# A change to a kernel

A Trainium2 kernel in Tile. Each change is traced through the code before it is run; then its result is given, and at the end why.

## The inputs

From the reference program:

~~~python
D_MODEL = 1024
BATCH = 1
SEQ = 2048
DEPTH = 1
DEC_BATCH = 8
DEC_SEQ = 16
PAST_LEN = 128
CHUNK = 64
GDN_HEADS = 4
GDN_HEAD_DIM = 128
GDN_WIDTH = GDN_HEADS * GDN_HEAD_DIM
SC_WIDTH = D_MODEL - GDN_WIDTH
GDN_CONV = 4
SC_CONV = 3
D_FF = -(-8 * D_MODEL // (3 * 256)) * 256
EPS = 1e-6
OFF_QKV = 3 * GDN_WIDTH
OFF_Z = OFF_QKV + GDN_WIDTH
OFF_B = OFF_Z + GDN_HEADS
OFF_A = OFF_B + GDN_HEADS
OFF_SB = OFF_A + SC_WIDTH
OFF_SC = OFF_SB + SC_WIDTH
IN_DIM = OFF_SC + SC_WIDTH
kernel_name = 'hybrid_gdn_shortconv_stream_step'
_drawn_inputs = setup_inputs
def setup_inputs(seed: int = 0) -> dict:
    key = jax.random.key(seed)
    ks = jax.random.split(key, 24)
    f32 = jnp.float32
    def nrm(k, shape, scale):
        return jax.random.normal(k, shape, f32) * scale
    def gain(k, shape):
        return 1.0 + 0.02 * jax.random.normal(k, shape, f32)
    dt = jnp.exp(jax.random.uniform(ks[9], (DEPTH, GDN_HEADS), f32, np.log(1e-3), np.log(1e-1)))
    return {
        'x_prompt': nrm(ks[0], (BATCH, SEQ, D_MODEL), 1.0),
        'x_sample': nrm(ks[1], (DEC_BATCH, DEC_SEQ, D_MODEL), 1.0),
        'cache_gdn_conv': nrm(ks[2], (DEPTH, DEC_BATCH, GDN_CONV - 1, 3 * GDN_WIDTH), 1.0),
        'state_gdn': nrm(ks[3], (DEPTH, DEC_BATCH, GDN_HEADS, GDN_HEAD_DIM, GDN_HEAD_DIM), 0.05),
        'cache_sc_conv': nrm(ks[4], (DEPTH, DEC_BATCH, SC_CONV - 1, SC_WIDTH), 1.0),
        'norm_mix_pre': gain(ks[5], (DEPTH, D_MODEL)),
        'w_in': nrm(ks[6], (DEPTH, D_MODEL, IN_DIM), D_MODEL ** -0.5),
        'conv_qkv_w': nrm(ks[7], (DEPTH, GDN_CONV, 3 * GDN_WIDTH), GDN_CONV ** -0.5),
        'a_log': jnp.log(jax.random.uniform(ks[8], (DEPTH, GDN_HEADS), f32, 1.0, 16.0)),
        'dt_bias': dt + jnp.log(-jnp.expm1(-dt)),
        'gdn_norm_w': gain(ks[10], (DEPTH, GDN_HEAD_DIM)),
        'conv_sc_w': nrm(ks[11], (DEPTH, SC_CONV, SC_WIDTH), SC_CONV ** -0.5),
        'w_o': nrm(ks[12], (DEPTH, D_MODEL, D_MODEL), D_MODEL ** -0.5),
        'norm_mix_post': gain(ks[13], (DEPTH, D_MODEL)),
        'norm_ffn_pre': gain(ks[14], (DEPTH, D_MODEL)),
        'w_gate': nrm(ks[15], (DEPTH, D_MODEL, D_FF), D_MODEL ** -0.5),
        'w_up': nrm(ks[16], (DEPTH, D_MODEL, D_FF), D_MODEL ** -0.5),
        'w_down': nrm(ks[17], (DEPTH, D_FF, D_MODEL), D_FF ** -0.5),
        'norm_ffn_post': gain(ks[18], (DEPTH, D_MODEL)),
    }
def setup_inputs(seed=0):
    import zlib
    import numpy as np
    out = dict(_drawn_inputs(seed))
    spreads = {}
    factors = {'gdn_norm_w': 5.744, 'norm_mix_post': 3.327, 'norm_ffn_pre': 3.429, 'norm_ffn_post': 5.037}
    for name, (base, spread) in spreads.items():
        noise = np.random.default_rng([zlib.crc32(name.encode()), seed]).standard_normal(out[name].shape)
        drawn = base * np.exp(spread * noise) if base else spread * noise
        out[name] = __import__('jax').numpy.asarray(drawn.astype(out[name].dtype))
    for name, factor in factors.items():
        out[name] = (out[name] * factor).astype(out[name].dtype)
    return out
~~~

## The kernel

This version passes the check below. Parts that the changes do not touch are left out, as marked.

~~~python
from contextlib import ExitStack
import numpy as np
import concourse.bass as bass
import concourse.tile as tile
from concourse import mybir
from concourse._compat import with_exitstack
F32 = mybir.dt.float32
F32R = mybir.dt.float32r
BF16 = mybir.dt.bfloat16
AF = mybir.ActivationFunctionType
ALU = mybir.AluOpType
PSUM = bass.MemoryType.PSUM
DRAM = bass.MemoryType.DRAM
P = 128
D = 1024
KD = D // P
# ... lines 17 to 19 left out
NT = 17
# ... lines 21 to 23 left out
EPS = 1e-6
NEG = -1.0e30
GROUPS = [[0, 1, 2, 3], [4, 5, 6, 7], [8, 9, 10], [11, 12, 16], [13, 14, 15]]
PLACE = {t: (gi, i) for gi, g in enumerate(GROUPS) for i, t in enumerate(g)}
MAXT = max(len(g) for g in GROUPS)
W1 = MAXT * P
WF = max(W1, 2 * P + NS * (LS + 3))
# ... lines 31 to 36 left out
PLAN = {0: (13, 19, 21, 25, 31, 34, 38, 51, (66, 68, 70), 75),
# ... lines 38 to 47 left out
NR, NKV, NACC = 3, 2, 3
# ... lines 49 to 59 left out
FCHUNKS = [range(0, 4), range(4, 8), range(8, 12), range(12, 16), range(16, 22)]
# ... lines 61 to 103 left out
):
    nc = tc.nc
    V, A, G, T = nc.vector, nc.scalar, nc.gpsimd, nc.tensor
    const = ctx.enter_context(tc.tile_pool(name="const", bufs=1))
# ... lines 108 to 126 left out
    neghalf = const.tile([P, 4 * MAXT], F32, name="neghalf")
    V.memset(neghalf, -0.5)
    def rstd(small, ss, n, scale, eps, tag):
        m = small.tile([P, n], F32, tag=tag[0] + "m", name=tag + "m")
        V.tensor_scalar(out=m, in0=ss, scalar1=scale, scalar2=eps, op0=ALU.mult, op1=ALU.add)
        r = small.tile([P, n], F32, tag=tag + "r", name=tag + "r")
        G.tensor_tensor(out=r, in0=m, in1=neghalf[:, :n], op=ALU.pow)
        return r
# ... lines 135 to 140 left out
    with ExitStack() as ph:
        psd = ps_p.enter_context(tc.tile_pool(name="psd", bufs=NPD, space=PSUM))
        pst = ps_p.enter_context(tc.tile_pool(name="pst", bufs=NPT, space=PSUM))
        gp = ph.enter_context(tc.tile_pool(name="gdn", bufs=1))
        wk = ph.enter_context(tc.tile_pool(name="wk", bufs=1))
        small = ph.enter_context(tc.tile_pool(name="small", bufs=2))
# ... lines 147 to 158 left out
        half = gp.tile([P, 4 * MAXT], F32, name="half")
# ... lines 160 to 169 left out
        cp = inner.enter_context(tc.tile_pool(name="cp", bufs=2))
# ... lines 171 to 206 left out
        def x_rows_load(tiles, i, nx):
            if not i:
                nx["ss"] = small.tile([P, 2 * MAXT], F32, tag="xss", name="xss")
                nx["hi"], nx["lo"], nx["xk"] = [], [], []
            nx["xt"] = []
            for q in range(2):
                xt = cp.tile([P, W1], F32, tag="x", name="xt")
# ... lines 214 to 216 left out
        def x_rows(i, nx):
            for q, xt in enumerate(nx["xt"]):
                acc = nx["ss"][:, q * MAXT + i:q * MAXT + i + 1]
                with tc.issue_after(mark["A"].ins):
                    A.activation(xt, xt, AF.Square, accum_out=acc)
        def x_factors(tiles, nx):
            n = len(tiles)
            ss = nx["ss"]
# ... lines 225 to 258 left out
                mark["rest"] = V.tensor_tensor(out=wl[:, c], in0=wr[:, c], in1=wh[:, c].bitcast(F32), op=ALU.subtract)
# ... lines 260 to 286 left out
        def flush(ins=None):
# ... lines 288 to 292 left out
        def conv_qkv(tiles, ci, ps, dst, rb):
# ... lines 294 to 297 left out
            acc = cp.tile([P, WF], F32, tag="acc", name="acc", bufs=NACC)
# ... lines 299 to 314 left out
            mark["V"] = taps(acc[:, :f], lambda d: R[:, d:d + f], w, 4)
            def silu():
                mark["A"] = A.activation(dst[:, :pc], acc[:, :pc], AF.Silu)
                if npr < n:
                    A.activation(sl(dst[:, pc:c]), segments(acc, pc, 0, 3 + LS)[:, :, 3:], AF.Silu)
            held_silu.append(silu)
            if rb is not None:
# ... lines 322 to 327 left out
        def sumsq(ps, n, ss, h):
            sq = cp.tile([P, W1], F32, tag="cs", name="sq")
            A.activation(sq[:, :n * P], ps[:, :n * P], AF.Square)
            V.tensor_reduce(out=ss[:, :4 * n].rearrange("p (t h) -> p h t", h=H)[:, h], in_=sq[:, :n * P].rearrange("p (t d) -> p t d", d=P),
                            axis=AX.X, op=ALU.add)
        def sm(nm, w=4 * MAXT):
            return small.tile([P, w], F32, tag=nm, name=nm)
        def finish_block(j, ps, g):
# ... lines 336 to 339 left out
            if kind == "k":
                o = gp.tile([P, W1], F32, tag="kT", name="kT", bufs=H)
                conv_qkv(tiles, 4 + h, ps, o, rb)
                g["kT"].append(o)
# ... lines 344 to 348 left out
            if kind == "q":
                o = gp.tile([P, W1], F32, tag="qT", name="qT", bufs=H)
                conv_qkv(tiles, h, ps, o, rb)
                g["qT"].append(o)
# ... lines 353 to 356 left out
            if kind == "v":
                raw = cp.tile([P, W1], F32, tag="vraw", name="vraw", bufs=NKV)
                conv_qkv(tiles, 8 + h, ps, raw, rb)
                def later():
                    _, t3 = turned(raw, n)
                    for i in range(n):
                        A.activation(g["vt"][:, h, i], t3[:, i], AF.Copy, scale=g["rt"][:, 4 * i + h:4 * i + h + 1])
                return later
            if kind == "z":
                src = ps[:, :c]
                if rb is not None:
# ... lines 368 to 373 left out
            if kind == "C":
                g["cs"] = cs = cp.tile([P, W1], F32, tag="cs", name="cs")
                if rb is None:
# ... lines 377 to 379 left out
            if kind == "H":
                cs = g["cs"]
                g["acc"] = acc = cp.tile([P, WF], F32, tag="acc", name="acc", bufs=NACC)
                u = cp.tile([P, 3 + WF], F32, tag="R", name="u", bufs=NR)
                f = pc
                G.tensor_copy(u[:, 0:2], shist[:, h, :])
                V.tensor_mul(u[:, 2:2 + pc], cs[:, :pc], ps[:, :pc])
                G.tensor_copy(shist[:, h, :], u[:, pc:pc + 2])
# ... lines 388 to 393 left out
                mark["A"] = A.activation(acc[:, :f], u[:, 2:2 + f], AF.Copy, scale=w[:, 2:3])
                mark["V"] = taps(acc[:, :f], lambda d: u[:, d:d + f], w, 3)
            if kind == "B":
                acc = g["acc"]
                last = h == 3 and g["gi"] + 1 == len(GROUPS)
                yo = wk.tile([P, W1], F32, tag="ye", name="yo") if last else cp.tile([P, W1], F32, tag="cs", name="yo")
                V.tensor_mul(yo[:, :pc], acc[:, :pc], ps[:, :pc])
                if pc < c:
                    V.tensor_mul(v(yo), segments(acc, pc, 0, 2 + LS)[:, :, 2:], v(ps))
                if rb is not None:
                    V.tensor_mul(yo[:, :c], yo[:, :c], rb[:, :c])
                if last:
                    last_stores.append((mixs[g["gi"]][:, h, :], yo[:, :c]))
                else:
                    nc.scalar.dma_start(out=mixs[g["gi"]][:, h, :], in_=yo[:, :c])
        def gate_matmuls(hi, lo, n, ks=range(KD), ps=None):
            ps = ps or bank()
            for k in ks:
                for v in (hi, lo):
                    T.matmul(ps[:16, :n * P], wba[:, k, :], v[k][:, :n * P], start=(k == 0 and v is hi), stop=(k == KD - 1 and v is lo))
            return ps
        def gate_parts(nx, n):
# ... lines 416 to 422 left out
            A.activation(bsb[:, :c], ps[:, :c], AF.Identity, scale=gsct[:, 0:1], bias=gbia[:, 0:1])
            nx["bsb"] = bsb
        def gate_products(g, ps):
# ... lines 426 to 429 left out
            A.activation(bsb[:, :c], src, AF.Identity, scale=gsct[:16, 0:1], bias=gbia[:16, 0:1])
            g["bsb"] = bsb
        def gate_rates(g):
            n, bsb = g["n"], g["bsb"]
            ps = bank()
            w = 16 if g["rb"] is not None else P
# ... lines 436 to 445 left out
            else:
                V.tensor_reduce(out=y3, in_=ps[:, :P * n].rearrange("p (t q c) -> p t c q", q=4, c=32)[:, :, 0:8], axis=AX.X, op=ALU.add)
            V.tensor_scalar_max(mx[:, :m], yv[:, :m], 0.0)
            V.scalar_tensor_tensor(ab[:, :m], yv[:, :m], -1.0, yv[:, :m], op0=ALU.mult, op1=ALU.max)
            A.activation(e[:, :m], ab[:, :m], AF.Exp, scale=-1.0)
            V.tensor_scalar_add(u[:, :m], e[:, :m], 1.0)
            A.activation(l[:, :m], u[:, :m], AF.Ln)
            V.scalar_tensor_tensor(cr[:, :m], u[:, :m], -1.0, e[:, :m], op0=ALU.add, op1=ALU.subtract)
# ... lines 454 to 462 left out
        def gate_sums(g):
# ... lines 464 to 480 left out
            with tc.issue_after(A.activation(tl[:, :m], tl[:, :m], AF.Exp).ins):
# ... lines 482 to 487 left out
                A.activation(sb[:, :m].rearrange("p (t h) -> p t h", h=H), g["sp3"][:, :n, 0:4], AF.Exp, scale=-1.0)
# ... lines 489 to 502 left out
        def decay_mask(g, i):
            dt, nG, t = g["dt"], g["nG"], g["tiles"][i]
            with tc.issue_after(mark["V"].ins):
                for h in range(H):
                    V.scalar_tensor_tensor(dt[:, i, h, :], dt[:, i, h, :], nG[:, 4 * i + h:4 * i + h + 1],
                                           neg_s if t == SAMPLE else neg_p, op0=ALU.add, op1=ALU.add)
            if i + 1 == g["n"]:
                A.activation(dt[:, :i + 1], dt[:, :i + 1], AF.Exp)
        def decay_scale(g, i):
            dt = g["dt"][:, i]
            V.tensor_mul(dt, dt, bc(g["c2"][:, 4 * i:4 * i + 4]))
        def key_norms(g):
            m = 4 * g["n"]
            ssk, c2, rt = g["ssk"], sm("c2"), sm("rt")
            V.tensor_scalar_add(ssk[:, :m], ssk[:, :m], EPS)
            G.tensor_tensor(out=rt[:, :m], in0=ssk[:, :m], in1=half[:, :m], op=ALU.pow)
            V.reciprocal(c2[:, :m], ssk[:, :m])
            V.tensor_mul(c2[:, :m], c2[:, :m], g["beta"][:, :m])
            V.tensor_mul(g["tl"][:, :m], g["tl"][:, :m], c2[:, :m])
            g.update(c2=c2, rt=rt)
        def pair_keys(g, i):
            c = slice(i * P, (i + 1) * P)
# ... lines 525 to 528 left out
        def pair_queries(g, i):
            c = slice(i * P, (i + 1) * P)
# ... lines 531 to 534 left out
        def solve_load(g):
# ... lines 536 to 538 left out
            with tc.issue_after(wloads[-1].ins):
                nc.sync.dma_start(out=Ts, in_=half_eye)
            pk = wk.tile([P, H, P], F32, tag="kl", name="pk").rearrange("p h c -> p (h c)").rearrange("p (i x) -> p i x", i=32)
            if n < MAXT:
                G.memset(pk, 0.0)
            if g["npr"] < n:
                G.memset(U[:, g["npr"]], 0.0)
            for b in range(4):
                r = slice(32 * b, 32 * b + 32)
# ... lines 548 to 566 left out
        def level_a(g):
            n, npr, ud, td = g["n"], g["npr"], g["ud"], g["td"]
            ps = bank()
            for i in range(npr):
                for h in range(H):
                    q = (4 * i + h) * 32
                    for b in (0, 64):
                        r1, r2 = slice(b, b + 32), slice(b + 32, b + 64)
                        T.matmul(ps[r2, q:q + 32], AU[r1, i, h, r2], td[r1, i, h, :], start=True, stop=True)
# ... lines 576 to 578 left out
            with tc.issue_after(ins.ins):
                for b in range(2):
                    r = slice(32 * b, 32 * b + 32)
                    A.copy(AU[r, :npr, :, r], td[r, :npr])
                for b in range(4):
                    r = slice(32 * b, 32 * b + 32)
                    (V.tensor_copy if g["gi"] else A.copy)(U[r, :n, :, r], ud[r, :n])
            g["xs"] = xs
        def level_b(g):
            npr, ud, xs = g["npr"], g["ud"], g["xs"]
            ps = bank()
            for i in range(npr):
                for h in range(H):
                    q = (4 * i + h) * 32
                    for b in (0, 64):
                        r1, r2 = slice(b, b + 32), slice(b + 32, b + 64)
                        T.matmul(ps[r2, q:q + 32], ud[r2, i, h, :], xs[r2, i, h, 0:32], start=True, stop=True)
                        T.matmul(ps[r1, q:q + 32], xs[r2, i, h, 0:32], ud[r2, i, h, :], start=True, stop=True)
            p4 = lambda r: ps[r, 0:128 * npr].rearrange("p (t h c) -> p t h c", t=npr, h=H)
            for b in (0, 64):
                r1, r2 = slice(b, b + 32), slice(b + 32, b + 64)
                V.tensor_scalar_mul(U[r1, :npr, :, r2], p4(r1), -1.0)
                if b == 0:
                    V.tensor_scalar_mul(AU[r2, :npr, :, r1], p4(r2), -1.0)
            G.memset(AU[0:32, :npr, :, 32:64], 0.0)
        LO, HI = slice(0, 64), slice(64, 128)
# ... lines 605 to 630 left out
        def out_norm(g, i, o):
            sso = small.tile([P, H], F32, tag="sso", name="sso")
            for h in range(H):
                A.activation(junko, o[:, h, :], AF.Square, accum_out=sso[:, h:h + 1])
            e = small.tile([P, H], F32, tag="sqe", name="sqe")
            V.tensor_scalar(out=e, in0=g["ssq"][:, 4 * i:4 * i + 4], scalar1=EPS, scalar2=P * P * EPS, op0=ALU.add, op1=ALU.mult)
            V.tensor_add(e, e, sso)
            f = rstd(small, e, H, 1.0 / P, 0.0, "of")
            for h in range(H):
                A.activation(o[:, h], o[:, h], AF.Copy, scale=f[:, h:h + 1])
        def out_turn(g, i, o):
# ... lines 642 to 645 left out
            V.scalar_tensor_tensor(ot, h4(ps), g_hd, g["sz"][:, :, i * P:(i + 1) * P], op0=ALU.mult, op1=ALU.mult)
            if i + 1 < g["npr"] or g["gi"] + 1 < len(GROUPS):
                nc.scalar.dma_start(out=mixo[g["tiles"][i]], in_=ot)
            else:
                last_stores.append((mixo[g["tiles"][i]], ot))
        def tail_keys(g, i):
            kl = wk.tile([P, H, P], F32, tag="kl", name="kl")
            for h in range(H):
                A.activation(kl[:, h], g["kt"][:, h, i], AF.Copy, scale=g["tl"][:, 4 * i + h:4 * i + h + 1])
            return kl
        def chunk(g, i):
            c = slice(i * P, (i + 1) * P)
# ... lines 658 to 662 left out
            for h in range(H):
                q = 4 * i + h
                V.scalar_tensor_tensor(r[:, h], ps[:, h * P:(h + 1) * P], g["neG"][:, q:q + 1], g["vt"][:, h, i],
                                       op0=ALU.mult, op1=ALU.add)
# ... lines 667 to 670 left out
            for h in range(H):
                A.activation(o[:, h], ps[:, h * P:(h + 1) * P], AF.Copy, scale=g["eG"][:, 4 * i + h:4 * i + h + 1])
# ... lines 673 to 684 left out
            for h in range(H):
                V.scalar_tensor_tensor(Sn[:, h, :], S[:, h, :], g["eL"][:, 4 * i + h:4 * i + h + 1],
                                       ps[:, h * P:(h + 1) * P], op0=ALU.mult, op1=ALU.add)
# ... lines 688 to 697 left out
        def sample_start(g, i):
            kz, qz = (wk.tile([P, 1024], F32, tag=tg, name=nm)[:, :32 * NS] for tg, nm in (("As", "kz"), ("Ts", "qz")))
            pair = small.tile([P, 2], F32, tag="pair", name="pair", bufs=1)
            with tc.issue_after(mark["V"].ins):
                V.tensor_reduce(out=pair, in_=smask.rearrange("p (j e) -> p e j", e=2), axis=AX.X, op=ALU.add)
            G.memset(kz, 0.0)
            G.memset(qz, 0.0)
            kl = AU[:, MAXT - 1]
            G.tensor_tensor(out=kl, in0=g["kt"][:, :, i, :], in1=bc(g["tl"][:, 4 * i:4 * i + 4]), op=ALU.mult)
            smp.update(kz=kz, qz=qz, kl=kl, neG=g["neG"][:, 4 * i:4 * i + 4], r=g["vt"][:, :, MAXT - 1], yt=[q[:, W1 - P:] for q in g["qT"]],
                       o=g["sz"][:, :, W1 - P:], ye=g["dt"][:, MAXT - 1, 0:2], pair=pair)
        def sample_head(g, i, h):
            c = slice(i * P, (i + 1) * P)
# ... lines 711 to 714 left out
            for z, src in ((kz, g["kT"][h]), (qz, g["qT"][h])):
                z2, s2 = (a.rearrange("p (j x) -> p j x", j=NS // 2) for a in (z, src[:, c]))
                for e in range(2):
                    G.tensor_copy(z2[:, :, 48 * e:48 * e + LS], s2[:, :, LS * e:LS * e + LS])
# ... lines 719 to 725 left out
            V.scalar_tensor_tensor(r[:, h, :], ps[:, :P], smp["neG"][:, h:h + 1], g["vt"][:, h, i, :],
                                   op0=ALU.mult, op1=ALU.add)
# ... lines 728 to 737 left out
            V.tensor_mul(ye, yt[h].unsqueeze(1).broadcast_to([P, 2, P]), smp["pair"].unsqueeze(2).broadcast_to([P, 2, P]))
            yield
            pss = [bank(), bank(), obank(), tbank()]
            for j, ps in enumerate(pss):
                r_ = slice(32 * j, 32 * j + 32)
                T.matmul(ps[:, :2 * P], kl[r_, h, :], ye[r_].rearrange("p s v -> p (s v)"), start=True, stop=True)
            for s in range(NS):
                V.scalar_tensor_tensor(st[:, s], st[:, s], g["eLs"][:, NS * h + s:NS * h + s + 1],
                                       pss[s // 2][:, s % 2 * P:s % 2 * P + P], op0=ALU.mult, op1=ALU.add)
# ... lines 747 to 756 left out
        def plan(g, nx, events):
            gi, n, npr = g["gi"], g["n"], g["npr"]
            def at(t, f, *a):
                events.setdefault(t, []).append(lambda: f(*a))
# ... lines 761 to 763 left out
            rates, sums, decay, mask, norms, pairs, load, store, levels, chunks = PLAN[gi]
# ... lines 765 to 768 left out
            for i in range(n):
                at(mask + i, decay_mask, g, i)
                at(pairs + 3 * (i // 2) + i % 2 - 1, decay_scale, g, i)
                at(pairs + 3 * (i // 2), pair_keys, g, i)
# ... lines 773 to 793 left out
            if nx is not None:
# ... lines 795 to 827 left out
        region = ph.enter_context(ExitStack())
# ... lines 829 to 835 left out
        G.memset(idle.bitcast(F32), 0.0)
# ... lines 837 to 839 left out
        for k in range(KD):
            raw = (U if k < 4 else AU)[:, k % 4].rearrange("p h c -> p (h c)")[:, :c]
            nc.sync.dma_start(out=raw, in_=xs0[k])
            raws.append(raw)
# ... lines 844 to 847 left out
        wba_after = mark["rest"]
        for k, raw in enumerate(raws):
            if k % 2:
                sq = cp.tile([P, W1], F32, tag="cs" if k < 4 else "vraw", name="sq", bufs=2 if k < 4 else NKV)
            else:
                sq = xbuf()
                sqs.append(sq)
            with tc.issue_after(mark["cast"].ins), tc.issue_after(mark["rest"].ins):
                if k in (1, 3):
                    V.tensor_mul(sq[:, :c], raw, raw)
                else:
                    A.activation(sq[:, :c], raw, AF.Square)
# ... lines 860 to 879 left out
        G.memset(hist, 0.0)
        G.memset(shist, 0.0)
# ... lines 882 to 884 left out
        G.memset(wbag, 0.0)
        with tc.issue_after(mark["hi"].ins):
            A.copy(wba[:, :, 0:8], wba_r)
            A.activation(nega, vec[:, 141:145], AF.Exp)
        with tc.issue_after(wba_after.ins):
# ... lines 890 to 898 left out
        rx = rstd(small, psn[:, :2 * n].rearrange("p (t c) -> p t c", c=2)[:, :, 0], n, 1.0 / D, EPS, "x")
# ... lines 900 to 904 left out
        G.memset(U, 0.0)
        def constants():
            with tc.issue_after(wloads[-1].ins):
                nc.sync.dma_start(out=masks, in_=consts[:, 256:904])
        events = {9: [constants]}
        def caches():
            with tc.issue_after(wloads[-1].ins):
                nc.sync.dma_start(out=cch, in_=cache_c)
                nc.sync.dma_start(out=sch, in_=cache_s)
        for gi, tiles in enumerate(GROUPS):
            if gi == 1:
                events.setdefault(30, []).append(caches)
# ... lines 917 to 943 left out
            if nx is not None:
# ... lines 945 to 961 left out
        gpost = op.tile([P, D], F32, name="gpost")
        ojunk = op.tile([P, 512], BF16, name="ojunk")
        spare = [op.tile([P, D], F32, tag="hx", name="hx"), op.tile([P, KD, P], F32, tag="ht", name="ht"),
                 oa.tile([P, KD, P], F32, tag="mr", name="mr")]
        wo = {k: [oa.tile([P, D], F32R, name=f"{nm}{k}") for nm in ("woh", "wol")] for k in reversed(range(KD))}
# ... lines 967 to 974 left out
        for k in range(KD):
# ... lines 976 to 981 left out
            else:
                wr = op.tile([P, D], F32, tag="xo", name="wor", bufs=2)
# ... lines 984 to 986 left out
            if k < 2:
                ready_m.append(mix_split(early_m[k]))
# ... lines 989 to 991 left out
        def o_load(t):
# ... lines 993 to 999 left out
            xt = op.tile([P, D], F32, tag="xo", name="xo", bufs=2)
            nc.sync.dma_start(out=xt, in_=x[t])
            return mr, xt
        rows_in, omark = {0: o_load(0)}, {}
        def o_tile(t):
            mr, xt = rows_in.pop(t)
# ... lines 1006 to 1017 left out
            ss = op.tile([P, 4], F32, tag="oss", name="oss", bufs=2)
            for n in range(2):
                A.activation(ojunk, pss[n], AF.Square, accum_out=ss[:, n:n + 1])
            V.tensor_add(ss[:, 0:1], ss[:, 0:1], ss[:, 1:2])
            r = rstd(op, ss[:, 0:1], 1, 1.0 / D, EPS, "ox")
            for n in range(2):
                c = slice(n * 512, (n + 1) * 512)
                V.scalar_tensor_tensor(pss[n], pss[n], r, gpost[:, c], op0=ALU.mult, op1=ALU.mult)
                omark["V"] = V.tensor_add(xt[:, c], xt[:, c], pss[n])
            nc.scalar.dma_start(out=x2d[t], in_=xt)
            if t + 1 < NT:
                o_rows(t, xt, ss)
            else:
                omark["last"] = lambda: o_rows(t, xt, ss)
        def o_rows(t, xt, ss):
            for n in range(2):
                omark["A"] = A.activation(ojunk, xt[:, n * 512:(n + 1) * 512], AF.Square, accum_out=ss[:, 2 + n:3 + n])
            V.tensor_add(ss[:, 2:3], ss[:, 2:3], ss[:, 3:4])
            r = rstd(op, ss[:, 2:3], 1, 1.0 / D, EPS, "oy")
            hx = op.tile([P, D], F32, tag="hx", name="hx") if t else spare[0]
            V.tensor_scalar_mul(hx, xt, r)
# ... lines 1039 to 1057 left out
    SUMS = ("sA", "sB", "sC", "sD")
    SUMF = range(12, 20, 2)
    def down_chunk(ch):
        c = len(FCHUNKS[ch]) // 2
        def load(q):
            r = []
            for f in (FCHUNKS[ch][2 * q], FCHUNKS[ch][2 * q + 1]):
                t = dr.tile([P, D], F32, tag="dr", name="dr", bufs=4)
                with tc.issue_after(wl[0].ins) if not dring else ExitStack():
# ... lines 1067 to 1069 left out
        def part(i, q):
# ... lines 1071 to 1073 left out
            elif i == 2:
                V.tensor_sub(b12, b22, b12)
            elif i == 3:
                V.tensor_sub(b11, b22, b11)
            elif i == 5:
# ... lines 1079 to 1084 left out
            else:
                pool, b = (dr, NDR) if m < NDR else (da, NDQ) if m < NDR + 2 + NDQ else (dn, NDW - NDR - 2 - NDQ)
                w = pool.tile([P, 2, 512], F32R, tag="dw", name="dw", bufs=b)
                w = [w[:, 0], w[:, 1]]
            with tc.issue_after(cast[0].ins) if cast else ExitStack():
                A.copy(w[0], v)
            e = V if n % 3 == 2 else G
# ... lines 1092 to 1110 left out
    dorder = range(len(FCHUNKS))
    late = ctx.enter_context(ExitStack())
    KH = KD // 2
    PARTS = ("B11", "T3", "T1", "T2", "B21", "T4", "B22")
    HW = max(len(g) for g in FGROUPS) * P // 2
    with ExitStack() as ph:
        ks = ctx.enter_context(tc.tile_pool(name="ks", bufs=1, reuse_waits="tile"))
# ... lines 1118 to 1127 left out
        def ffn_sums(gi, hs, fs, sums=None, ks=range(KH)):
            hw = len(FGROUPS[gi]) * P // 2
            t3, t2 = sums or ([], [])
            for k in ks:
                b11, b12, b21, b22 = blocks(gi, hs, k)
                t3.append(fs.tile([P, HW], F32, tag="t3", name="ft3", bufs=KH)[:, :hw])
                V.tensor_sub(t3[k], b22, b12)
                V.tensor_sub(b12, b12, b11)
                t2.append(fs.tile([P, HW], F32, tag="t2", name="ft2", bufs=KH)[:, :hw])
                V.tensor_sub(t2[k], b22, b12)
            return t3, t2
        def ffn_prep(gi, hs, sums=None, fs=None):
# ... lines 1140 to 1142 left out
            for nm in PARTS:
                for k in range(KH):
                    b11, b12, b21, b22 = blocks(gi, hs, k)
                    if nm == "T3" and not sums:
                        t3.append(ks.tile([P, 512], F32R, tag=SUMS[k], name="ft3").bitcast(F32)[:, :hw])
                        V.tensor_sub(t3[k], b22, b12)
                    elif nm == "T1" and not sums:
                        V.tensor_sub(b12, b12, b11)
                    elif nm == "T2" and not sums:
                        V.tensor_sub(b12, b22, b12)
                    elif nm == "T4":
# ... lines 1154 to 1159 left out
                    X[nm][0].append(h)
                    X[nm][1].append(l)
                yield X
        with tc.tile_pool(name="fs", bufs=1, reuse_waits="tile") as fs:
# ... lines 1164 to 1168 left out
            for i in range(len(PARTS)):
                with tc.issue_after(omark["A"].ins), tc.issue_after(omark["V"].ins):
# ... lines 1171 to 1179 left out
        def gu_weights(gi, f):
            pool = fb if (gi * NF + f) % 2 else fe
            rg = pool.tile([P, D], F32, tag="rg", name="rg")
            ru = pool.tile([P, D], F32, tag="ru", name="ru")
            a11, a12, a21, a22 = rg[:, :512], rg[:, 512:], ru[:, :512], ru[:, 512:]
            e0 = V if gi else G
# ... lines 1186 to 1188 left out
            elif gi:
# ... lines 1190 to 1200 left out
            for i, (v, e) in enumerate(((a11, e0), (s[2], V), (s[0], G), (s[1], V), (a12, e0), (a22, e0), (s[3], V))):
                w = wpair()
                if v is None:
# ... lines 1204 to 1212 left out
        def ffetch(n=7):
            if n == 7 and not forder:
                return
            if not fpend or len(fpend[-1][2]) == 7:
                gi, f = forder.pop(0)
                fpend.append((gi, f, [], gu_weights(gi, f)))
            for _ in range(n):
                fpend[-1][2].append(next(fpend[-1][3]))
        def product(ps, w, b, first):
# ... lines 1222 to 1224 left out
            for k in range(KH):
                c = slice(k * P, (k + 1) * P)
                for ci, (w_, b_) in enumerate(((wh, bh), (wh, bl), (wl, bh))):
                    T.matmul(ps, w_[:, c], b_[k][:, :hw], start=(first and k == 0 and ci == 0),
                             stop=(k == KH - 1 and ci == 2), skip_group_check=not first)
# ... lines 1230 to 1243 left out
        side = ExitStack()
        ffetch(7 - NWE)
        def gate_up(gi, f, X, banks):
# ... lines 1247 to 1252 left out
            b1, b3, b4, b2 = banks
            s1, s7, s5 = ct("m1"), ct("m7"), ct("m5")
            A.copy(s1, b1)
            A.copy(s7, b3)
            ins = A.copy(s5, b4)
            with tc.issue_after(ins.ins):
                while fstores:
                    nc.scalar.dma_start(**fstores.pop(0))
            product(b1, w["A12"], X["B21"], False)
# ... lines 1262 to 1265 left out
            V.tensor_add(u2, s1, b2)
            (V if gi else G).tensor_tensor(out=s7, in0=s7, in1=s5, op=ALU.add)
            sg0 = ct("m5")
            A.activation(sg0, b1, AF.Silu)
            c21, c12 = ct("c21"), ct("c12")
            V.tensor_add(c21, u2, b3)
            (V if gi else G).tensor_tensor(out=s7, in0=s7, in1=u2, op=ALU.add)
# ... lines 1273 to 1275 left out
            q, c = kk // 2, len(FCHUNKS[ch]) // 2
# ... lines 1277 to 1286 left out
            gmark["V"] = V.tensor_mul(v2, s7, c12)
            if n % 2:
                for vi, v in enumerate((v1, v2)):
                    fstores.append(dict(out=lastd[ch][:, kk % 2, q, vi * 64:vi * 64 + 64], in_=v[:, hw - 64:hw]))
            if kk % 2:
# ... lines 1292 to 1296 left out
                for j in range(n // 2):
                    fstores.append(dict(out=partd[gi][ch][j, :, 1:7, q, :], in_=pt[:, :, j * P:(j + 1) * P]))
            else:
                fstores.append(dict(out=partd[gi][ch][:, :, 0, q, :].rearrange("j p c -> p j c"),
# ... lines 1301 to 1305 left out
        for gi in range(len(FGROUPS)):
            if gi:
                *_, hid = ffn_prep(gi, hs, t3)
            for f in range(NF):
                gate_up(gi, f, hid, gu_start(gi, f, hid))
                if (gi, f) == (0, 0):
                    omark["last"]()
# ... lines 1313 to 1316 left out
                if gi + 1 < len(FGROUPS):
                    if 4 <= f < 4 + KD:
                        with tc.issue_after(wl[0].ins):
                            hs.append(next(hload))
                    if f in SUMF:
                        with tc.issue_after(gmark["V"].ins):
                            t3 = ffn_sums(gi + 1, hs, fd, t3 if f > SUMF[0] else None, [SUMF.index(f)])
                elif f == 2:
                    side.close()
                    dr = late.enter_context(tc.tile_pool(name="dr", bufs=1, reuse_waits="tile", side="right"))
                    c = len(FCHUNKS[0]) // 2
                    a = dr.tile([P, 2, c * P], F32, tag="ar0", name="ar0")
                    with tc.issue_after(wl[0].ins):
                        nc.sync.dma_start(out=a, in_=partd[0][0][0, :, 0:2].rearrange("p i q c -> p i (q c)"))
                    first_parts = [dr.tile([P, 2, c * P], F32R, name=f"as0{i}") for i in range(3)]
                elif f == 4:
                    with tc.issue_after(gmark["A"].ins), tc.issue_after(gmark["V"].ins):
# ... lines 1334 to 1336 left out
                    a = dr.tile([P, 2, c * P], F32, tag="ar0", name="ar0")
                    with tc.issue_after(wl[0].ins):
# ... lines 1339 to 1341 left out
                elif f == 7:
                    with tc.issue_after(gmark["A"].ins), tc.issue_after(gmark["V"].ins):
# ... lines 1344 to 1347 left out
                elif 10 <= f < 12 + NDR:
                    with tc.issue_after(gmark["A"].ins), tc.issue_after(gmark["V"].ins):
                        prep_step(1)
    with ExitStack() as ph:
        da = ph.enter_context(tc.tile_pool(name="da", bufs=1, reuse_waits="tile"))
        dn = ph.enter_context(tc.tile_pool(name="dn", bufs=1, reuse_waits="tile"))
        MC = max(len(c) for c in FCHUNKS)
        def acc_add(dst, ps, eng=V):
            return eng.tensor_tensor(out=dst, in0=dst, in1=ps, op=ALU.add)
        def rows(u):
            gi, j = u
            g, hw = FGROUPS[gi][0] * P, len(FGROUPS[gi]) * P // 2
            n = P if j < len(FGROUPS[gi]) // 2 else 64
            return [(g + j * P, n), (g + hw + j * P, n)]
        yr = y.rearrange("t p d -> (t p) d")
        def load_x2(xt, p0, r0, n):
            while n:
                t, o = divmod(r0, P)
                m = min(n, P - o)
                nc.sync.dma_start(out=xt[p0:p0 + m], in_=x2d[t][o:o + m])
                p0, r0, n = p0 + m, r0 + m, n - m
        def split(v, e, first=False):
            n = v.shape[-1]
            a = da.tile([P, 2, MC * P // 2], F32R, tag="as", name="as", bufs=NDA)
            ins = A.copy(a[:, 0, :n], v)
            if first:
                cast[:] = [ins]
            e.tensor_tensor(out=a[:, 1, :n], in0=v, in1=a[:, 0, :n].bitcast(F32), op=ALU.subtract)
            return a
        def load_parts(src, lo, hi, front=False):
            n = src.shape[-2] * P
            a = da.tile([P, 4 * MC * P // 2], F32, tag="ar", name="ar", bufs=3)
            a = a[:, :(hi - lo) * n].rearrange("p (i c) -> p i c", c=n)
            (nc.gpsimd if front else nc.sync).dma_start(out=a, in_=src[:, lo:hi].rearrange("p i q c -> p i (q c)"))
            return [a[:, i] for i in range(hi - lo)]
        def product(ps, ch, a, i, start):
            c = len(FCHUNKS[ch]) // 2
            while (ch, i, c - 1) not in dring:
                prep_step(1)
            for q in range(c):
                w = dring[ch, i, q]
# ... lines 1389 to 1427 stand in the diff
            gi, j = u
            c = len(FCHUNKS[ch]) // 2
            end = ch == len(FCHUNKS) - 1
            src = partd[gi][ch][j]
            duo = pairs.index(u) < 2
            ready = first_parts[:2] if (ch, u) == (0, pairs[0]) else first_parts[2:] if (ch, u) == (0, pairs[1]) else []
            if duo:
                parts = ready + load_parts(src, len(ready), 7 if len(ready) == 2 else 4, not ch)
                yield
            else:
                parts = load_parts(src, 0, 2) + load_parts(src, 2, 4)
            if u == pairs[1] and not ch or u != pairs[1] and ch or not duo:
                parts += load_parts(src, 4, 7)
            if u not in acc:
                acc[u] = dn.tile([P, 4, 512], F32, name=f"acc{gi}_{j}")
            a1, a3, a2, a4 = (acc[u][:, i] for i in range(4))
            b1, b2, b3, b4 = (fbank() for _ in range(4))
            for i, (b, mid, dst) in enumerate(((b1, True, a4), (b2, True, a4), (b3, True, a4), (b4, True, a4),
                                               (b1, False, a1), (b2, False, a2), (b3, False, a3))):
                if i == 3 and len(parts) == 4:
# ... lines 1448 to 1467 stand in the diff
            a1, a2 = load_parts(src, 0, 2)
            if u not in acc:
                acc[u] = [dn.tile([P, 512], F32, name=f"accs{h}") for h in range(2)]
            c1, c2 = acc[u]
            b1, b2 = fbank(), fbank()
            a1, a2 = split(a1, V), split(a2, V)
            product(b1, ch, a1, 0, True)
            product(b2, ch, a1, 1, True)
# ... lines 1476 to 1492 stand in the diff
                gpo = dn.tile([P, D], F32, name="gpo")
                nc.sync.dma_start(out=gpo, in_=rows_[1].partition_broadcast(P))
                junk = dn.tile([P, 512], BF16, name="junkd")
            spare = 0 if end else NDW - 7 * (len(chunk) // 2) + 2
            duo = [down_pair(ch, u, False) for u in pairs[:2]]
            for i in (0, 1, 0, 0, 1, 1) + (0, 1) * 5 if not ch else (0, 1) * 8:
                next(duo[i])
            for d in duo:
                next(d, None)
            cast.clear()
# ... lines 1503 to 1514 stand in the diff
    a["x"] = np.concatenate([f["x_prompt"].reshape(16, P, D), f["x_sample"].reshape(1, P, D)])
    xt = a["x"].reshape(NT * P, D).T.reshape(KD, P, NT * P)
    a["xT"] = np.concatenate([xt[:, :, t * P:(t + 1) * P] for g in GROUPS for t in g], axis=2)
    a["xs0"] = a["xT"][:, :, :len(GROUPS[0]) * P]
    w = f["w_in"][0]
    off = {"q": 0, "k": 512, "v": 1024, "z": 1536, "B": 2056, "C": 2568, "H": 3080}
    order = [("k", h) for h in range(4)] + [("v", h) for h in range(4)] + [("q", h) for h in range(4)]
    order += [("z", h) for h in range(4)]
    for b in range(4):
        order += [("C", b), ("H", b), ("B", b)]
    a["w_in"] = np.stack([w[:, off[c] + P * b:off[c] + P * (b + 1)].reshape(KD, P, P).transpose(1, 0, 2) for c, b in order])
    w_ba = w[:, 2048:2056].reshape(KD, P, 8).transpose(1, 0, 2)
    a["w_o"] = f["w_o"][0].reshape(KD, P, D)
    gu = np.stack([f["w_gate"][0], f["w_up"][0]])
    a["w_gu"] = gu.reshape(2, KD, P, NF, P).transpose(3, 0, 2, 1, 4)
    a["w_dn"] = f["w_down"][0].reshape(NF, P, D)
    conv_w = f["conv_qkv_w"][0].reshape(4, 12, P).transpose(2, 1, 0)
    sc_w = f["conv_sc_w"][0].reshape(3, 4, P).transpose(2, 1, 0)
    gates = np.zeros((P, 6), np.float32)
    gates[:, 0:4] = f["a_log"].reshape(1, 4)
    gates[:, 4] = ([-1.0] * 4 + [1.0] * 4) * 16
    gates[4:8, 5] = f["dt_bias"].reshape(4)
    a["cache_c"] = f["cache_gdn_conv"][0].reshape(NS, 3, 12, P).transpose(3, 2, 0, 1)
    a["cache_s"] = f["cache_sc_conv"][0].reshape(NS, 2, 4, P).transpose(3, 2, 0, 1)
    a["state"] = f["state_gdn"][0]
    a["vecs"] = np.concatenate([f["norm_mix_pre"][0].reshape(KD, P).T, f["norm_ffn_pre"][0].reshape(KD, P).T,
                                f["gdn_norm_w"][0].reshape(1, P).T, conv_w.reshape(P, 48), sc_w.reshape(P, 12),
                                w_ba.reshape(P, 64), gates], axis=1)
    a["rows"] = np.concatenate([f["norm_mix_post"], f["norm_ffn_post"]])
    a["consts"] = shape_constants()
    return {k: np.ascontiguousarray(v) for k, v in a.items()}
_OUTS = [("y", (NT, P, D)), ("conv_p", (P, 12, 3)), ("sc_p", (P, 4, 2)), ("state_p", (P, H, P)),
         ("conv_s", (P, 12, NS, 3)), ("sc_s", (P, 4, NS, 2)), ("state_s", (NS, H, P, P))]
def kernel(**inputs):
# ... lines 1549 to 1552 left out
    for name, a in pack(inputs).items():
        arrays[f"in_{name}"] = a
        args.append(nc.dram_tensor(f"in_{name}", a.shape, mybir.dt.from_np(a.dtype), kind="ExternalInput").ap())
    for name, shape in _OUTS:
        args.append(nc.dram_tensor(f"out_{name}", shape, F32, kind="ExternalOutput").ap())
# ... lines 1558 to 1561 left out
    return (
        o["y"][:16].reshape(1, 2048, D),
        o["y"][16].reshape(8, 16, D),
# ... lines 1565 to 1571 left out
~~~

## The check

Each version is built for the chip and then run in the instruction-level simulator with its race detector on. The run must end, and the outputs must be finite and agree with the reference within bounds. A version can fail by a data race, a semaphore race, a deadlock, NaN or inf, wrong values, a read of memory that it has not written, or a refusal by the build. The simulator fills memory that was never written with NaN and refuses most reads of bytes that still belong to an earlier tile. Tile gives a tile its slot at its first write; tiles of one tag take their slots in the order in which the code first writes them, while other ready work may be reordered; a deadlock over slots is found when the kernel is built.

## Change 1, to the kernel above

~~~diff
--- before.py
+++ after.py
@@ -1389,39 +1389,28 @@
                 for ci, (x_, y_) in enumerate(((0, 0), (0, 1), (1, 0))):
                     T.matmul(ps, a[:, x_, q * P:(q + 1) * P], w[y_], start=(start and q == 0 and ci == 0),
                              stop=(q == c - 1 and ci == 2), skip_group_check=True)
-        def finish(v, places, tail=False, hold=False):
-            m = dr.tile([P, D], F32, tag="dr", name="xm", bufs=4).rearrange("p (h c) -> p h c", h=2) if tail else None
-            m = [m[:, h] for h in range(2)] if tail else v
+        def finish(v, places, first=0, apart=False):
+            m = dr.tile([P, D], F32, tag="dr", name="xm", bufs=4).rearrange("p (h c) -> p h c", h=2) if apart else None
+            m = [m[:, h] for h in range(2)] if apart else v
             xt = dr.tile([P, D], F32, tag="dr", name="xr", bufs=4)
             for p0, (r0, n) in places:
                 load_x2(xt, p0, r0, n)
             ss = dn.tile([P, 2], F32, tag="ss2", name="fss2", bufs=2)
-            for h in range(2):
-                A.activation(junk, v[h], AF.Square, accum_out=ss[:, h:h + 1])
-                if tail:
-                    ins = V.tensor_mul(m[h], v[h], gpo[:, 512 * h:512 * h + 512])
-            V.tensor_add(ss[:, 0:1], ss[:, 0:1], ss[:, 1:2])
-            r = rstd(dn, ss[:, 0:1], 1, 1.0 / D, EPS, "f3" if tail else "f4" if held_rows else "f2")
-            if not tail:
-                for h in range(2):
-                    ins = V.tensor_mul(v[h], v[h], gpo[:, 512 * h:512 * h + 512])
-            def rest(h, ins=None):
-                c = slice(512 * h, 512 * h + 512)
-                with tc.issue_after(ins.ins) if ins else ExitStack():
-                    ins = V.scalar_tensor_tensor(xt[:, c], m[h], r, xt[:, c], op0=ALU.mult, op1=ALU.add)
-                for p0, (r0, n) in places:
-                    (nc.scalar if (tail or hold) and not h else nc.sync).dma_start(out=yr[r0:r0 + n, c], in_=xt[p0:p0 + n, c])
-                return ins
-            if hold:
-                held_rows.append(rest)
-                return
-            if tail:
-                ins = held_rows[0](0, ins)
-            for h in range(2):
-                ins = rest(h, ins if tail else None)
-            if tail:
-                for q, h in ((0, 1), (1, 0), (1, 1)):
-                    ins = held_rows[q](h, ins)
+            r = dn.tile([P, 1], F32, tag="fr", name="fr", bufs=2)
+            def half(h):
+                A.activation(junk, v[h], AF.Square, scale=D ** -0.5, accum_out=ss[:, h:h + 1])
+                if h == first:
+                    V.tensor_scalar_add(ss[:, h:h + 1], ss[:, h:h + 1], EPS)
+                V.tensor_mul(m[h], v[h], gpo[:, 512 * h:512 * h + 512])
+            def rest():
+                G.tensor_scalar(out=r, in0=ss[:, 1 - first:2 - first], scalar1=ss[:, first:first + 1], scalar2=-0.5,
+                                op0=ALU.add, op1=ALU.pow)
+                for h in (first, 1 - first):
+                    c = slice(512 * h, 512 * h + 512)
+                    V.scalar_tensor_tensor(xt[:, c], m[h], r, xt[:, c], op0=ALU.mult, op1=ALU.add)
+                    for p0, (r0, n) in places:
+                        (nc.scalar if apart and h == first else nc.sync).dma_start(out=yr[r0:r0 + n, c], in_=xt[p0:p0 + n, c])
+            return half, rest
         def evac(dst, ps, ch):
             return A.copy(dst, ps) if ch == 0 else acc_add(dst, ps)
         def down_pair(ch, u, last):
@@ -1448,20 +1437,27 @@
                     parts += load_parts(src, 4, 7)
                 e = V if i in ((0,) if end else (0, 3)) or (duo and not ch and len(ready) < 2) else G
                 product(b, ch, ready[i] if i < len(ready) else split(parts[i], e, duo and not ch), i, mid)
-                if dst is a4 and i:
+                if end and i > 4:
+                    V.tensor_sub(dst, dst, b)
+                elif dst is a4 and i:
                     acc_add(a4, b)
                 else:
                     evac(dst, b, ch)
+                if end and i == 3:
+                    V.tensor_sub(a2, a4, a2)
+                    V.tensor_sub(a3, a4, a3)
+                    r1, r2 = rows(u)
+                    half2, rest2 = finish((a2, a4), [(0, r2)], 1)
+                    half2(1)
+                    half1, rest1 = finish((a1, a3), [(0, r1)], 0, last)
+                if end and i > 3:
+                    (half1, half2, half1)[i - 4](i == 6)
+                    if i > 4:
+                        (rest2, rest1)[i - 5]()
                 if last:
                     prep_step(c)
                 if duo:
                     yield
-            if end:
-                V.tensor_sub(a2, a4, a2)
-                V.tensor_sub(a3, a4, a3)
-                r1, r2 = rows(u)
-                finish((a1, a3), [(0, r1)], hold=last)
-                finish((a2, a4), [(0, r2)], hold=last)
             yield
         def down_single(ch, u):
             src = lastd[ch]
@@ -1476,17 +1472,17 @@
             evac(c2, b1, ch)
             product(b1, ch, a2, 4, False)
             product(b2, ch, a2, 6, False)
-            end = ch == len(FCHUNKS) - 1
-            with tc.high_priority() if end else ExitStack():
-                ins = evac(c1, b1, ch)
-                with tc.issue_after(ins.ins) if end else ExitStack():
-                    acc_add(c2, b2)
-            if end:
+            evac(c1, b1, ch)
+            acc_add(c2, b2)
+            if ch == len(FCHUNKS) - 1:
                 r1, r2 = rows(u)
-                finish(acc[u], [(0, r1), (64, r2)], True)
+                half, rest = finish(acc[u], [(0, r1), (64, r2)])
+                half(0)
+                half(1)
+                rest()
         pairs = [(gi, j) for gi, g in enumerate(FGROUPS) for j in range(len(g) // 2)]
         single = (len(FGROUPS) - 1, len(FGROUPS[-1]) // 2)
-        acc, held_rows = {}, []
+        acc = {}
         for ch, chunk in enumerate(FCHUNKS):
             end = ch == len(FCHUNKS) - 1
             if ch == 2:
@@ -1503,12 +1499,12 @@
             if not end:
                 down_single(ch, single)
             for k, u in enumerate(pairs[2:], 2):
+                if end and k == len(pairs) - 1:
+                    down_single(ch, single)
                 for _ in down_pair(ch, u, k == len(pairs) - 1):
                     pass
                 if k <= 6:
                     prep_step(spare * (k - 1) // 5 - spare * (k - 2) // 5)
-            if end:
-                down_single(ch, single)
 def pack(i):
     f = {k: np.asarray(v) for k, v in i.items()}
     a = {}
~~~

### Trace

1. The diff, hunk by hunk.
   - `finish` hunk: the signature becomes `(v, places, first=0, apart=False)`. `xt` (tag "dr", bufs=4) and the optional `m` (same tag) stay. `ss` (tag "ss2", bufs=2) stays. `r` is a new tile, tag "fr", bufs=2, replacing the `rstd` tiles. The body splits into closures `half(h)` and `rest()`.
   - `down_pair` hunk: for `end`, b2 and b3 are subtracted directly from a2 and a3. The `a4 - a2` and `a4 - a3` steps move to i == 3. The halves run at i = 3, 4, 5, 6 and the rests at 5 and 6.
   - `down_single` hunk: the high priority and `issue_after` go; `half(0)`, `half(1)`, `rest()` are called. `held_rows` goes.
   - Last hunk: the final `down_single` moves before the last pair.

2. Arithmetic of the block combination. The tuple sends i = 0..3 to a4 and i = 4, 5, 6 to a1, a2, a3. The old result is a2' = a4 - (a2 + b2). The new one runs `V.tensor_sub(a2, a4, a2)` at i == 3 and then `V.tensor_sub(dst, dst, b)` at i = 5, giving (a4 - a2) - b2, which is the same. a3 at i = 6 is likewise. i = 4 is not `> 4`, so a1 still goes through `evac`. a4 gets its last addition at i == 3, before both subtractions. This closes.

3. In-place scaling of a4. `half2(1)` runs `V.tensor_mul(m[h], v[h], gpo...)` with m = v, so a4 is overwritten by its scaled value. The readers of unscaled a4 are the two subtractions, written above that call, and the Square, written above the multiply. Nothing after i == 3 reads a4 apart from rest2. This closes.

4. Norm. Square with `scale=D ** -0.5` sums x²/D. The column `first` gets EPS once. `G.tensor_scalar` adds the other column and raises the sum to -0.5. For first=1, in0 is `ss[:, 0:1]` and scalar1 is `ss[:, 1:2]`; for first=0 they swap. The value equals the old `rstd`. The operands are SBUF [P,1] fp32 on GpSimd, with no PSUM. `ALU.pow` already ran on that engine as `tensor_tensor`; the Trainium skill does not say whether the scalar form differs. ACTIVATE with an immediate scale and an accumulator output is within what the Trainium skill's ScalarE pages describe.

5. Indices. `(half1, half2, half1)[i - 4](i == 6)` passes False, False, True. These act as 0, 0, 1 in `ss[:, h:h + 1]`, `v[h]`, `512 * h` and `h == first`. Calls per pair: half2(1), half1(0), half2(0) then rest2, half1(1) then rest1. Every half is done before its rest. The local name `half` inside `finish` and `down_single` does not rebind the outer `half` tile. This closes.

6. How many `ss` tiles are alive at once? `ss` has bufs=2. One pair alone: A2's ss is first written at i = 3 and last read at i = 5; A1's is first written at i = 4 and last read at i = 6. That is two live, which fits. The first two pairs are not run alone, however: `duo = [down_pair(ch, u, False) for u in pairs[:2]]` with `for i in ... else (0, 1) * 8: next(duo[i])`, and `end` covers ch = 4 for them too.

7. The duo by hand for ch = 4. The first `next` on each stops at the `yield` after `load_parts`. Nexts 2 to 8 do i = 0..6, alternating between the generators. Call the pairs A and B. Code order of the relevant writes:
   - A, i = 3: half2(1), first write of ss_A2, live 1.
   - B, i = 3: half2(1), first write of ss_B2, live 2.
   - A, i = 4: half1(0), first write of ss_A1, which needs a third slot.
   - B, i = 4: half1(0), first write of ss_B1.
   - A, i = 5: half2(0) writes column 0 of ss_A2, then rest2 reads ss_A2 for the last time.
   - B, i = 5: the same for ss_B2.
   
   So ss_A1 can get a slot only when ss_A2 or ss_B2 is released, and both releases stand later in the code.

8. Can those later instructions be brought forward? Other ready work may be reordered, so rest2 of A could run before half1(0) of A if nothing ties them. half2(0) of A needs a2 after `V.tensor_sub(dst, dst, b)` from b2, which does not touch ss_A1. The tie lies in `A.activation(junk, v[h], AF.Square, ..., accum_out=ss[:, h:h + 1])`. `junk = dn.tile([P, 512], BF16, name="junkd")` is one tile made once, in a pool with bufs=1, and every half writes all 512 columns of it. A write after a write on one tile is a tracked dependency, so half2(0) of A comes after half1(0) of B, which comes after half1(0) of A.

9. Closing the chain. half1(0) of A is the instruction that first writes ss_A1, through its accumulator output. It waits for a slot from ss_A2 or ss_B2. ss_A2 is released after rest2 of A, whose `G.tensor_scalar` reads column 0 as written by half2(0) of A. half2(0) of A waits for half1(0) of A through `junk`. The route through ss_B2 is the same: half2(0) of B writes `junk` later still. The cycle is closed on both slots.

10. Did the old code avoid this? Its `finish` wrote both columns and ran the reduction in one call after the loop, with the last read of `ss` in `rstd`. Its ss tiles were therefore never held across a yield, and bufs=2 sufficed. The change stretches the lifetime over two yields of the duo.

11. The "dr" tag. A takes two `xt` at i = 3 and B takes two, which is exactly four. The weight loads also use tag "dr" with bufs=4; whether any load of the last chunk still comes after i = 3 depends on `prep_step`, whose lines are left out. No verdict rests on it.

12. The "fr" tag. First writes are A2 at i = 5, B2 at i = 5, A1 at i = 6, B1 at i = 6. A2's readers, the two `scalar_tensor_tensor` in rest2, stand before A1's write and need nothing later. Two slots are enough.

13. The moved `down_single`. Its acc tiles were made in earlier chunks. Its `finish` is complete before the last pair begins, so it holds one ss and one `xt` only. The last pair takes `m` and two `xt`, three of the four "dr" slots. The closure `rest` stores with `yr[r0:r0 + n, c]` from the right rows, as before. This closes.

14. Weighing. The arithmetic, the indices and the moved call hold. The fault is the ss2 slot count in the interleaved pairs of the last chunk: four live tiles over two slots, with `junk` forbidding the reordering that could free one. It follows from the traced order and not from timing, and slot allocation at build time meets it before any value is computed. The forecast is a deadlock reported by the build.

Verdict before the run: it deadlocks (chance of passing: 4 in 100).

### Result

The version was refused by the build.

~~~text
AssertionError: tensor_scalar on nc.gpsimd: op0=add and op1=pow must each be one of bypass, add, subtract, mult, max, min, is_equal, is_gt, is_ge, is_le, is_lt, the Pool engine's TENSOR_SCALAR op set (neuron-cc: NCC_IXCG966 "Instruction engine check failed (Pool)"; a bit-vector op pair is a Vector-engine-only form there, NCC_IBIR766). not_equal and the bit-vector ops run on nc.vector.tensor_scalar; divide, pow, mod and abs_max on neither engine's tensor_scalar
  line 1555, in kernel: kernel_body(tc, *args)
  line 1495, in kernel_body: next(duo[i])
  line 1456, in down_pair: (rest2, rest1)[i - 5]()
  line 1406, in rest: G.tensor_scalar(out=r, in0=ss[:, 1 - first:2 - first], scalar1=ss[:, first:first + 1], scalar2=-0.5,
~~~

## Trying a fix

The message refuses `tensor_scalar` on `nc.gpsimd` because `op1=pow` is outside Pool's listed set; `op0=add` is inside it. Line 1406 is the change's fused reduction in `rest`, reached from line 1456, where i = 5 calls `rest2`, and from line 1495, the duo. A repair needs the sum and then the power as `tensor_tensor`, the form in which `rstd` and `key_norms` already run pow on Pool, with `neghalf` as exponent. No other printed Pool `tensor_scalar` exists. Tracing stopped before slots were scheduled, so steps 6 to 9 still apply: ss_A2, ss_B2, ss_A1 and ss_B1 are all first written before `rest2` of A, while tag "ss2" has 2 slots and `junk` orders the halves. Four slots supply those lifetimes without undoing the split halves.

~~~diff
--- before.py
+++ after.py
@@ -1396,5 +1396,5 @@
             for p0, (r0, n) in places:
                 load_x2(xt, p0, r0, n)
-            ss = dn.tile([P, 2], F32, tag="ss2", name="fss2", bufs=2)
+            ss = dn.tile([P, 2], F32, tag="ss2", name="fss2", bufs=4)
             r = dn.tile([P, 1], F32, tag="fr", name="fr", bufs=2)
             def half(h):
@@ -1404,6 +1404,6 @@
                 V.tensor_mul(m[h], v[h], gpo[:, 512 * h:512 * h + 512])
             def rest():
-                G.tensor_scalar(out=r, in0=ss[:, 1 - first:2 - first], scalar1=ss[:, first:first + 1], scalar2=-0.5,
-                                op0=ALU.add, op1=ALU.pow)
+                G.tensor_tensor(out=r, in0=ss[:, 0:1], in1=ss[:, 1:2], op=ALU.add)
+                G.tensor_tensor(out=r, in0=r, in1=neghalf[:, :1], op=ALU.pow)
                 for h in (first, 1 - first):
                     c = slice(512 * h, 512 * h + 512)
~~~

Both Pool operations use forms already present in the passing kernel, and the sum still contains EPS once. Four "ss2" slots hold the duo's four statistics, which breaks the cycle. Space should fit: four slots plus two for "fr" replace two plus the four `rstd` slots. The four `xt` tiles fill tag "dr" exactly, so a late weight load through left-out `prep_step` lines remains the main risk; the last chunk's weights are likely prepared earlier. Passing is more likely than not. Chance of passing: 82 in 100.

The patched version passed the check.

The run confirms that the two Pool `tensor_tensor` calls and four "ss2" slots build and give right values; the patched version was not run on a chip. The patch cures the fault for the check. It gives up the fused one-instruction form, but no split half. Four slots were never tested apart from the power, so their need is unproven. The forecast guessed at left-out `prep_step` lines. The sum could also go on VectorE.

## Why change 1 failed

The rule comes from the message: `tensor_scalar` on `nc.gpsimd` has its own operation set, and `pow` is outside it, although `tensor_tensor` on the same engine takes it. The refusal comes while the instruction is being built, before any slot is scheduled.

Before the change, `finish` took its power through `rstd`, which keeps add and mult in `V.tensor_scalar` and hands the power to `G.tensor_tensor` with the constant tile `neghalf`.

On a chip. The build refuses this version, so no program exists and nothing reaches a chip.

The trace in hindsight. Step 4 went wrong. It reached the deciding line, noted that `pow` "already ran on that engine as `tensor_tensor`", left open whether the scalar form differs, and moved on. The printed code gave a sign: `rstd` and `key_norms` both go to `G.tensor_tensor` with a constant tile, `neghalf` or `half`, for the power. A tile kept only to hold an exponent suggests that an immediate exponent is not available. Step 14 let the slot question settle the forecast, although the refusal of an operation is met before slots are assigned.

The slot deadlock of steps 6 to 9 was never run: the first build stopped earlier, and the patched version has four "ss2" slots. Its pass agrees with that count but does not show that two slots would have failed.

To carry over. When a change folds a tensor-operand operation into `tensor_scalar` on GpSimd, check both op0 and op1 against that instruction's own op set; `pow` being accepted in `tensor_tensor` does not carry over. Settle this before any slot or ordering question, since the refusal comes when the instruction is built.
